# A change to a kernel

A Trainium2 kernel in raw Bass. Each change is traced through the code before it is run; then its result is given, and at the end why.

## The inputs

From the reference program:

~~~python
D_MODEL = 1024
BATCH = 1
SEQ = 2048
DEPTH = 1
DEC_BATCH = 8
DEC_SEQ = 16
PAST_LEN = 1024
CHUNK = 64
MIX = D_MODEL
HEAD_DIM = 64
N_ATT_HEADS = 8
D_ATT = N_ATT_HEADS * HEAD_DIM
POOL_WINDOWS = (2, 4, 8, 16)
POOL_GROUP = 64
D_POOL = POOL_GROUP * len(POOL_WINDOWS)
POOL_STATE = max(POOL_WINDOWS) - 1
CONV_GROUP = 64
N_CONV_GROUPS = 4
D_CONV = CONV_GROUP * N_CONV_GROUPS
CONV_W = 3
Q_BLOCK = 128
EPS = 1e-6
IN_SPLITS = (D_POOL, D_POOL, D_ATT, D_ATT, D_ATT, D_ATT, N_ATT_HEADS, D_CONV, D_CONV, D_CONV, D_CONV)
IN_COLS = 2 * D_POOL + 4 * D_ATT + N_ATT_HEADS + 4 * D_CONV
kernel_name = "hybrid_pool_fox_shortconv_stream_step"
_drawn_inputs = setup_inputs
def setup_inputs(seed: int = 0) -> dict:
    key = jax.random.key(seed)
    ks = jax.random.split(key, 20)
    f32 = jnp.float32
    x_prompt = jax.random.normal(ks[0], (BATCH, SEQ, D_MODEL), f32)
    x_sample = jax.random.normal(ks[1], (DEC_BATCH, DEC_SEQ, D_MODEL), f32)
    cache_k = jax.random.normal(ks[2], (DEPTH, DEC_BATCH, PAST_LEN, N_ATT_HEADS, HEAD_DIM), f32)
    cache_v = jax.random.normal(ks[3], (DEPTH, DEC_BATCH, PAST_LEN, N_ATT_HEADS, HEAD_DIM), f32)
    cache_logf = jax.nn.log_sigmoid(3.0 + jax.random.normal(ks[4], (DEPTH, DEC_BATCH, PAST_LEN, N_ATT_HEADS), f32))
    state_pool = jax.random.normal(ks[5], (DEPTH, DEC_BATCH, POOL_STATE, D_POOL), f32)
    state_conv = jax.random.normal(ks[6], (DEPTH, DEC_BATCH, CONV_W - 1, D_CONV), f32)
    norm_g = 1.0 + 0.1 * jax.random.normal(ks[7], (DEPTH, D_MODEL), f32)
    w_in = jax.random.normal(ks[8], (DEPTH, D_MODEL, IN_COLS), f32) * D_MODEL ** -0.5
    b_f = 3.0 + 0.1 * jax.random.normal(ks[9], (DEPTH, N_ATT_HEADS), f32)
    q_norm_g = 1.0 + 0.1 * jax.random.normal(ks[10], (DEPTH, HEAD_DIM), f32)
    k_norm_g = 1.0 + 0.1 * jax.random.normal(ks[11], (DEPTH, HEAD_DIM), f32)
    pool_w = jax.random.normal(ks[12], (DEPTH, len(POOL_WINDOWS), POOL_GROUP, POOL_GROUP), f32) * POOL_GROUP ** -0.5
    pool_scale = 1.0 + 0.1 * jax.random.normal(ks[13], (DEPTH, D_POOL), f32)
    conv_w = jax.random.normal(ks[14], (DEPTH, CONV_W, D_CONV), f32) * CONV_W ** -0.5
    w_out = jax.random.normal(ks[15], (DEPTH, MIX, D_MODEL), f32) * (0.5 * MIX ** -0.5)
    return {"x_prompt": x_prompt, "x_sample": x_sample,
            "cache_k": cache_k, "cache_v": cache_v, "cache_logf": cache_logf,
            "state_pool": state_pool, "state_conv": state_conv,
            "norm_g": norm_g, "w_in": w_in, "b_f": b_f, "q_norm_g": q_norm_g, "k_norm_g": k_norm_g,
            "pool_w": pool_w, "pool_scale": pool_scale, "conv_w": conv_w, "w_out": w_out}
def setup_inputs(seed=0):
    import zlib
    import numpy as np
    out = dict(_drawn_inputs(seed))
    spreads = {}
    factors = {'cache_logf': 7.407, 'q_norm_g': 8.0, 'pool_scale': 4.273}
    for name, (base, spread) in spreads.items():
        noise = np.random.default_rng([zlib.crc32(name.encode()), seed]).standard_normal(out[name].shape)
        drawn = base * np.exp(spread * noise) if base else spread * noise
        out[name] = __import__('jax').numpy.asarray(drawn.astype(out[name].dtype))
    for name, factor in factors.items():
        out[name] = (out[name] * factor).astype(out[name].dtype)
    return out
~~~

## The kernel

This version passes the check below. Parts that the changes do not touch are left out, as marked.

~~~python
from collections import namedtuple
from contextlib import ExitStack
import concourse.bass as bass
from concourse import mybir
F32 = mybir.dt.float32
F32R = mybir.dt.float32r
BF16 = mybir.dt.bfloat16
ALU = mybir.AluOpType
ACT = mybir.ActivationFunctionType
AX_X = mybir.AxisListType.X
P = 128
D = 1024
KT = D // P
SEQ = 2048
PT = SEQ // P
NB, NQ, PAST = 8, 16, 1024
H, HD = 8, 64
DA = H * HD
NT = PT + 1
DP = DC = 256
POOL_WINDOWS = (2, 4, 8, 16)
HIST = 15
CONV_W = 3
EPS = 1e-6
Q0 = 2 * DP
CA = 4 * DA + H
C0 = Q0 + CA
MASKED = 1e38
ARENA = 212320
def wait_some(eng, sem, count):
    if not isinstance(count, int) or count > 0:
        eng.wait_ge(sem, count)
class Plan:
    def __init__(self, nc, ctx, size):
        self.nc, self.ctx, self.size = nc, ctx, size
        self.arena = ctx.enter_context(nc.sbuf_tensor("arena", [P, size // 4], F32))
        self.base = nc.sbuf_base - size
        self.psum = ctx.enter_context(nc.psum_tensor("banks", [P, 8, 512], F32))
class Part:
    def __init__(self, plan, stage):
        self.plan, self.stage = plan, stage
    def at(self, offset, name, shape, dt=F32):
        size = 2 if dt == BF16 else 4
        for d in shape[1:]:
            size *= d
        assert offset % 32 == 0 and offset + size <= self.plan.size, (name, offset, size)
        return self.plan.nc.alloc_sbuf_tensor_at(f"{self.stage}_{name}", shape, dt, offset=self.plan.base + offset)
    def banks(self, first, end):
        return self.plan.psum[:, first:end, :]
    def sem(self, name):
        return self.plan.ctx.enter_context(self.plan.nc.semaphore(f"{self.stage}_{name}"))
Input = namedtuple("Input", "sp pool act dve pe chunk_dead mix_landed states_landed")
PromptAttention = namedtuple("PromptAttention", "sp pool act dve pe stores_landed scores_dead outputs_gated")
SampleAttention = namedtuple("SampleAttention", "sp pool act dve pe scores_done first_values_done values_done "
                                                "rows_split probabilities_turned stores_landed")
OutputProjection = namedtuple("OutputProjection", "sp act dve pe")
def input_stage(plan, ident, x_prompt, x_sample, norm_g, w_in, q_norm_g, k_norm_g, b_f, cache_logf,
                pool_w, pool_scale, conv_w, state_pool, state_conv,
                new_k, new_v, new_k_s, new_v_s, q_all, gate_all, f_all, f_t_all, new_logf, new_logf_s,
                new_pool, new_conv, new_pool_s, new_conv_s, mix_all):
    GATE, VAL, KEY, QRY, POOL, CONV0, CONV1 = range(7)
    HALF = (DA + H) // 2
    G_REST = DA - HALF
    WIDTH = 2 * HALF
    NRAW = 4
    NBANK = 4
    NOUT = 4
    LAST_T = NT - 1
    TOK = NT * P
    T = 3 * P
    NCK = PT // 3
    TS = PAST // P
    def first_unit(ph):
        return (0, 2 * NT, 3 * NT, 4 * NT, 5 * NT, 5 * NT + 4 * (NCK + 1), 5 * NT + 8 * (NCK + 1))[ph]
    def unit(ph, t, part=0):
        if ph == GATE:
            return 2 * t + part
        return first_unit(ph) + (4 * t + part if ph >= POOL else t)
    N_UNITS = first_unit(CONV1) + 4 * (NCK + 1)
    def emptied_by(u):
        if u < first_unit(VAL):
            return "dve" if u % 2 else "act"
        if u < first_unit(POOL):
            return "act" if u < first_unit(KEY) else "dve"
        if u < first_unit(CONV0):
            return "act"
        return "dve" if (u - first_unit(CONV0)) % 4 in (1, 2) else "act"
    def emptied(u):
        return sum(emptied_by(n) == emptied_by(u) for n in range(u + 1))
    EMPTIED = [emptied(u) for u in range(N_UNITS)]
    m = Part(plan, "in")
    def chunk_tokens(c):
        return T if c < NCK else 2 * P
    xt_hi = [m.at(24576 * c, f"xt_hi{c}", [P, KT, chunk_tokens(c)], F32R) for c in range(NCK + 1)]
    xt_lo = [m.at(24576 * c + 4 * KT * chunk_tokens(c), f"xt_lo{c}", [P, KT, chunk_tokens(c)], F32R)
             for c in range(NCK + 1)]
    w_hi = m.at(139264, "w_hi", [P, KT, WIDTH], F32R)
    w_lo = m.at(155904, "w_lo", [P, KT, WIDTH], F32R)
    w_raw = m.at(172544, "w_raw", [P, NRAW, WIDTH])
    g_in = m.at(180864, "g_in", [P, KT])
    qk_g = m.at(180896, "qk_g", [P, 2, HD])
# ... lines 102 to 114 left out
    R = 191136
# ... lines 116 to 208 left out
    ROWS_AT = {GATE: Q0 + 3 * DA, VAL: Q0 + 2 * DA, KEY: Q0 + DA, QRY: Q0}
    def w_cols(ph):
        return WIDTH if ph == GATE else DA
    def wait_freed(eng, u):
        if u >= 0:
            eng.wait_ge(act_took if emptied_by(u) == "act" else dve_took, EMPTIED[u])
    def tile_of(buf, t):
        return buf[t // 3][:, :, t % 3 * P:(t % 3 + 1) * P]
    def slot(ph, t):
        n = NT * ph + t
        return n % NOUT, n // NOUT
    def columns(c):
        return [(False, 0, P), (True, P, NQ)] if c == NCK else [(False, 0, T)]
    def cut(buf, in_streams, start, lo, hi):
        if not in_streams:
            return buf[:, start + lo:start + hi]
        return buf[:, start:start + NB * NQ].rearrange("p (b t) -> p b t", b=NB)[:, :, lo:hi]
    def mix_slot(n):
        return n % 4, n // 4
    N_MIX = 4 * (NCK + 1)
# ... lines 229 to 242 left out
        def load_x(t):
            if t >= 2:
                sp.wait_ge(xt_ps, 2 * (t - 2) + 2)
            rows = x_prompt[t * P:(t + 1) * P, :] if t < PT else x_sample
            sp.dma_start(x[:, t % 2, :], rows).then_inc(x_in[t % 2], 16)
# ... lines 248 to 263 left out
        def store_mix(n):
            at, _ = mix_slot(n)
            half, j, c = (0, n % 2, n // 2) if n < 2 * (NCK + 1) else (1, *divmod(n - 2 * (NCK + 1), NCK + 1))
            sp.wait_ge(mixed, n + 1)
            sp.dma_start(mix_all[2 * half + j][:, c * T:c * T + chunk_tokens(c)],
                         mix[:, at, 0:chunk_tokens(c)]).then_inc(mix_stored[at], 16)
        def load_first_rows(ph):
            for k in range(NRAW):
                load_w(KT * ph + k)
        def load_other_rows(ph):
            for k in range(NRAW, KT):
                load_w(KT * ph + k)
# ... lines 276 to 410 left out
    def on_act(act, after_chunk):
        def square_x(t):
            act.wait_ge(x_in[t % 2], 16 * (t // 2 + 1))
            if t:
                act.wait_ge(x_sq, t)
            if t >= 2:
                act.wait_ge(x_rs, 2 * (t - 2) + 2)
            act.activation(ps_y[:, :, :].rearrange("p b n -> p (b n)"), x[:, t % 2, :], ACT.Square,
                           accum_out=x_ss[:, t % 2:t % 2 + 1]).then_inc(x_sq, 1)
        def split_xt(t):
            for b in range(2):
                act.wait_ge(xt_ps, 2 * t + b + 1)
                act.activation(tile_of(xt_hi, t)[:, 4 * b:4 * b + 4, :],
                               ps_x[:, b, :].rearrange("p (k n) -> p k n", n=P), ACT.Copy).then_inc(xt_h, 1)
        def split_w(n):
            ph, k = n // KT, n % KT
            act.wait_ge(w_loaded[n % NRAW], 16 * (n // NRAW + 1))
            if ph and k < KT - 1:
                act.wait_ge(w_used, (KT - 1) * (ph - 1) + k + 1)
            elif ph:
                act.wait_ge(proj, first_unit(ph))
            act.activation(w_hi[:, k, 0:w_cols(ph)], w_raw[:, n % NRAW, 0:w_cols(ph)], ACT.Copy,
                           scale=g_in[:, k:k + 1]).then_inc(w_hi_done, 1)
        def wait_out(ph, t):
            at, use = slot(ph, t)
            if use:
                act.wait_ge(stored[at], 16 * use)
        def gate(t):
            wait_out(GATE, t)
            at, u = slot(GATE, t)[0], unit(GATE, t)
            act.wait_ge(proj, u + 1)
            act.activation(out[:, at, 0:HALF], ps[:, u % NBANK, 0:HALF], ACT.Silu).then_inc(act_took, 1)
            act.wait_ge(proj, u + 2)
            act.activation(out[:, at, HALF:DA], ps[:, (u + 1) % NBANK, 0:G_REST], ACT.Silu).then_inc(gate_done, 1)
        def value(t):
            wait_out(VAL, t)
            v = unit(VAL, t)
            act.wait_ge(proj, v + 1)
            act.activation(out[:, slot(VAL, t)[0], :], ps[:, v % NBANK, :], ACT.Copy).then_inc(act_took, 1)
        def square_qk(ph, t):
            i, v = NT * (ph - KEY) + t, unit(ph, t)
            act.wait_ge(proj, v + 1)
            if i >= 2:
                act.wait_ge(qk_ss, i - 1)
            else:
                act.wait_ge(t_copied, 3)
            act.activation(ps_y[:, i % 2, :], ps[:, v % NBANK, :], ACT.Square).then_inc(qk_sq, 1)
        square_x(0)
        square_x(1)
        act.wait_ge(norm_g_in, 16)
        split_w(0)
        split_xt(0)
        split_w(1)
        split_xt(1)
        split_w(2)
        split_w(3)
        split_w(4)
        square_x(2)
        for k in (5, 6, 7):
            split_w(k)
        split_xt(2)
        gate(0)
        for t in range(2, NT):
            if t + 1 < NT:
                square_x(t + 1)
            gate(t - 1)
            if t + 1 < NT:
                split_xt(t + 1)
        for k in range(KT):
            split_w(KT * VAL + k)
        gate(LAST_T)
        value(0)
        act.wait_ge(z_done, 2)
        act.activation(mag[:, :, :], mag[:, :, :], ACT.Exp, scale=-1.0).then_inc(soft, 1)
        act.wait_ge(soft, 1)
        act.activation(mag[:, :, :], mag[:, :, :], ACT.Ln, bias=1.0).then_inc(soft, 1)
        for t in range(1, LAST_T):
            value(t)
        for k in range(KT):
            split_w(KT * KEY + k)
        value(LAST_T)
        for ph in (KEY, QRY):
            for t in range(LAST_T):
                square_qk(ph, t)
            for k in range(KT):
                split_w(KT * (ph + 1) + k)
            square_qk(ph, LAST_T)
        def channels(c, v, dst_rows, dst_streams, func):
            act.wait_ge(proj, v + 1)
            for in_streams, col, t in columns(c):
                src = cut(ps[:, v % NBANK, :], in_streams, col, 0, t)
                done = act.activation(dst_streams if in_streams else dst_rows, src, func)
            done.then_inc(act_took, 1)
        act.wait_ge(f_stored, 64)
        for c in range(NCK + 1):
            n = P if c == NCK else T
            for j in range(2):
                if c:
                    act.wait_ge(chunk_end, 2 * (c - 1) + j + 1)
                channels(c, unit(POOL, c, 2 * j), u[:, j, HIST:HIST + n], us[:, j, :, HIST:HIST + NQ], ACT.Copy)
# ... lines 511 to 514 left out
                    act.wait_ge(mixed, 2 * (c - 1) + j + 1)
                channels(c, unit(POOL, c, 2 * j + 1), gate_p[:, j, 0:n], cut(gate_p[:, j, :], True, P, 0, NQ), ACT.Silu)
        act.wait_ge(pool_mm, 2 * (NCK + 1))
        for j in range(2):
            ph = CONV0 + j
            for c in range(NCK + 1):
                n = P if c == NCK else T
                if c:
                    act.wait_ge(dve_took, EMPTIED[unit(ph, c - 1, 1)])
                elif j:
                    act.wait_ge(dve_took, EMPTIED[unit(CONV0, NCK, 1)])
                channels(c, unit(ph, c, 0), c_in[:, 0:n], cut(c_in, True, P, 0, NQ), ACT.Copy)
                if c == NCK and j == 0:
                    for k in range(KT):
                        split_w(KT * CONV1 + k)
                done = 2 * (NCK + 1) + (NCK + 1) * j + c
                if c or j:
                    act.wait_ge(mixed, done)
                channels(c, unit(ph, c, 3), gate_c[:, 0:n], cut(gate_c, True, P, 0, NQ), ACT.Silu)
                if j:
                    after_chunk(c)
    def on_dve(dve):
        def norm_x(t):
            dve.wait_ge(x_rs, 2 * t + 2)
            dve.tensor_scalar(x[:, t % 2, :], x[:, t % 2, :], x_rstd[:, t % 2:t % 2 + 1], None,
                              ALU.mult).then_inc(x_norm, 1)
        def split_xt(t):
            for b in range(2):
                dve.wait_ge(xt_h, 2 * t + b + 1)
                part = tile_of(xt_hi, t)[:, 4 * b:4 * b + 4, :]
                dve.tensor_tensor(tile_of(xt_lo, t)[:, 4 * b:4 * b + 4, :],
                                  ps_x[:, b, :].rearrange("p (k n) -> p k n", n=P), part.bitcast(F32),
                                  ALU.subtract).then_inc(xt_l, 1)
        def split_w(n):
            ph, k = n // KT, n % KT
            cols = slice(0, w_cols(ph))
            dve.wait_ge(w_hi_done, n + 1)
            dve.scalar_tensor_tensor(w_lo[:, k, cols], w_raw[:, n % NRAW, cols], g_in[:, k:k + 1],
                                     w_hi[:, k, cols].bitcast(F32), ALU.mult,
                                     ALU.subtract).then_inc(w_lo_done, 1)
        def logits(t):
            v = unit(GATE, t, 1)
            dve.wait_ge(gate_done, t + 1)
            dve.tensor_copy(fl_raw[:, t, :], ps[:, v % NBANK, G_REST:HALF]).then_inc(dve_took, 1)
        norm_x(0)
        norm_x(1)
        dve.wait_ge(norm_g_in, 16)
        split_w(0)
        split_xt(0)
        split_w(1)
        split_xt(1)
        split_w(2)
        split_w(3)
        split_w(4)
        norm_x(2)
        for k in (5, 6, 7):
            split_w(k)
        split_xt(2)
        logits(0)
        for t in range(2, NT):
            if t + 1 < NT:
                norm_x(t + 1)
            logits(t - 1)
            if t + 1 < NT:
                split_xt(t + 1)
        for k in range(KT):
            split_w(KT * VAL + k)
        logits(LAST_T)
        dve.wait_ge(bias_in, 16)
        dve.wait_ge(dve_took, EMPTIED[unit(GATE, LAST_T, 1)])
        dve.tensor_tensor(z_f[:, :, :], fl_raw[:, :, :],
                          bias[:, :].rearrange("p (o h) -> p o h", o=1).to_broadcast([P, NT, H]),
                          ALU.add).then_inc(z_done, 1)
        dve.wait_ge(z_done, 1)
        dve.scalar_tensor_tensor(mag[:, :, :], z_f[:, :, :], -1.0, z_f[:, :, :], ALU.mult,
                                 ALU.max).then_inc(z_done, 1)
        dve.wait_ge(soft, 2)
        dve.scalar_tensor_tensor(logf[:, :, :], z_f[:, :, :], 0.0, mag[:, :, :], ALU.min,
                                 ALU.subtract).then_inc(logf_done, 1)
        dve.memset(carry[:, 0, :], 0.0).then_inc(chain, 1)
        dve.memset(carry_s[:, 0, :], 0.0).then_inc(chain, 1)
        dve.wait_ge(sums_p, 1)
        dve.wait_ge(sums_s, 1)
        done = 2
        for t in range(1, PT):
            dve.wait_ge(chain, done)
            dve.tensor_tensor(carry[:, t, :], ps_x[:, 0, P + (t - 1) * H:P + t * H], carry[:, t - 1, :],
                              ALU.add).then_inc(chain, 1)
            done += 1
            if t <= TS:
                dve.tensor_tensor(carry_s[:, t, :], ps_x[:, 1, (t - 1) * NB * H:t * NB * H], carry_s[:, t - 1, :],
                                  ALU.add).then_inc(chain, 1)
                done += 1
        dve.wait_ge(chain, done)
        dve.tensor_tensor(f_p[:, :], ps_x[:, 0, 0:P], carry[:, :, :].rearrange("p t h -> p (t h)"),
                          ALU.add).then_inc(f_ready, 1)
        dve.wait_ge(sums_s, 2)
# ... lines 612 to 662 left out
        def link(ins):
            linked[0] += 1
            ins.then_inc(steps_v, 1)
            dve.wait_ge(steps_v, linked[0])
# ... lines 667 to 681 left out
                    def w(buf, lo, hi, part=slice(0, P)):
                        return buf[part, :, lo:hi]
                else:
                    uu, a, b = u[:, j, :], s_a, s_b
                    def w(buf, lo, hi, part=slice(0, P)):
                        return buf[part, lo:hi]
# ... lines 688 to 711 left out
        def wait_mix(n):
            at, use = mix_slot(n)
            if use:
                dve.wait_ge(mix_stored[at], 16 * use)
            else:
                for i in range(NOUT):
                    dve.wait_ge(stored[i], 16 * NT)
            return at
# ... lines 720 to 759 left out
                    def tap(k):
                        return zs[:, j, :, k:k + t] if in_streams else z[:, k:k + t]
# ... lines 762 to 799 left out
        def by_rows(u, t, k, c0, n):
            for q, (xa, wa) in enumerate(((xt_hi, w_hi), (xt_hi, w_lo), (xt_lo, w_hi))):
                mm = pe.matmul(ps[:, u % NBANK, 0:n], tile_of(xa, t)[:, k, :], wa[:, k, c0:c0 + n],
                               start=(k == 0 and q == 0), stop=(k == KT - 1 and q == 2))
            return mm
        def by_channels(u, c, k, c0):
            for q, (wa, xa) in enumerate(((w_hi, xt_hi), (w_hi, xt_lo), (w_lo, xt_hi))):
                mm = pe.matmul(ps[:, u % NBANK, 0:chunk_tokens(c)], wa[:, k, c0:c0 + P], xa[c][:, k, :],
                               start=(k == 0 and q == 0), stop=(k == KT - 1 and q == 2))
            return mm
        def warm(count):
            for n in range(count):
                pe.transpose(ps[:, 0, 0:P], ident[:, :], ident[:, :])
# ... lines 813 to 878 left out
        def pool_product(c, j):
            pe.wait_ge(pool_ready, 2 * c + j + 1)
            if c:
                pe.wait_ge(mixed, 2 * (c - 1) + j + 1)
            n = chunk_tokens(c)
            pe.matmul(ps_x[:, j, 0:n], pw[:, j, :], pooled[:, j, 0:n], start=True, stop=True).then_inc(pool_mm, 1)
# ... lines 885 to 912 left out
        def turn_ends(bank, at, rows, r):
            for j in range(2):
                mm = pe.transpose(ps_y[0:r, bank, at + j * P:at + (j + 1) * P], rows(j), ident[:, :])
            mm.then_inc(ends_t, 1)
# ... lines 917 to 936 left out
    def chunk_dead(eng, c):
        eng.wait_ge(proj, unit(CONV1, c, 3) + 1)
    def mix_landed(eng):
        for i in range(4):
            eng.wait_ge(mix_stored[i], 16 * (N_MIX // 4))
    def states_landed(eng):
        eng.wait_ge(states_out, 64)
    return Input(on_sp, on_pool, on_act, on_dve, on_pe, chunk_dead, mix_landed, states_landed)
def prompt_attention(plan, source, ident, q_all, k_all, v_all, gate_all, f_all, att_all):
    NJ = PT
    BLK = 8
    def e_chunks(j):
        return [(b, min(BLK, j + 1 - b)) for b in range(0, j + 1, BLK)]
    def quads(j):
        return [(b, min(4, j + 1 - b)) for b in range(0, j + 1, 4)]
    def e_before(j):
        return sum(len(e_chunks(n)) for n in range(j))
    def q_before(j):
        return sum(len(quads(n)) for n in range(j))
    NE, NQD, NG, NPREP = e_before(NJ), q_before(NJ), NJ // 2, 12
    NSLOT = 5
    NQC = 5
    NOB = 4
    PREP0 = 4
    AHEAD = 3
    LAG = 4
    KIND_K, KIND_QH, KIND_QL = range(3)
    def first_steps(c):
        return range(NPREP * (c - 3) // 3, NPREP * (c - 2) // 3) if c >= 3 else range(0)
    def prep_at(h, j):
        return [(h + 1, j - PREP0)] if h + 1 < H and PREP0 <= j < PREP0 + NPREP else []
    TURN_USE, PREP_USE = {}, {}
# ... lines 969 to 979 left out
    USER = {n: ("t", key) for key, n in TURN_USE.items()} | {n: ("p", key) for key, n in PREP_USE.items()}
# ... lines 981 to 1037 left out
    def tile_after(h, j, n):
        if j + n < NJ:
            return h, j + n
        return None if h == H - 1 else (h + 1, j + n - NJ)
    def scores_of(j):
        return s_ring[j % (AHEAD + 1)]
    def pair_ended(h, j, lag):
        if j >= lag:
            return h, (j - lag) // 2
        return None if h == 0 else (h - 1, (j - lag) // 2 + NG)
    def after(eng, sem, count):
        if count > 0:
            eng.wait_ge(sem, count)
    def on_sp(sp, first, following):
        def rows_of(src, h, t0, t1):
            return src[t0 * P:t1 * P, h * HD:(h + 1) * HD].rearrange("(t p) d -> p t d", p=P)
        def load_qk(h):
            par = h % 2
            if h >= 2:
                sp.wait_ge(split_done, (h - 1) * NPREP)
            for raw, src in ((k_raw, k_all), (q_raw, q_all)):
                sp.dma_start(raw[par][:, :, :], rows_of(src, h, 0, NJ)).then_inc(qk_in[par], 16)
        def load_v(h):
            if h:
                sp.wait_ge(vs_done, h)
            sp.dma_start(v_raw[:, :, :], rows_of(v_all, h, 0, NJ)).then_inc(v_in, 16)
        def load_f(h, c0, c1):
            sp.dma_start(f_b[h % 2][:, c0 * P:c1 * P].rearrange("p (t j) -> p t j", j=P),
                         f_all.rearrange("(t h) j -> h t j", h=H)[h:h + 1, c0:c1, :]
                         .rearrange("o t j -> (o t) j").partition_broadcast(P)).then_inc(f_in[h % 2], 16)
        def load_gates(h):
            if h >= 2:
                sp.wait_ge(gr_done, (h - 1) * NG)
            sp.dma_start(g_raw[h % 2][:, :, :], rows_of(gate_all, h, 0, NJ)).then_inc(g_in[h % 2], 16)
        def store(h, g):
            n = h * NG + g
            sp.wait_ge(ob_done, n + 1)
            sp.dma_start(att_all[2 * g * P:(2 * g + 2) * P, h * HD:(h + 1) * HD].rearrange("(t p) d -> p t d", p=P),
                         ob[:, n % NOB, :, :]).then_inc(stored[n % NOB], 16)
# ... lines 1077 to 1114 left out
        def high(dst, src):
            return pool.tensor_scalar(dst, src, 1.0, 0.0, ALU.mult, ALU.add)
# ... lines 1117 to 1148 left out
        def split_v(h):
            pool.wait_ge(v_in, 16 * (h + 1))
            high(vs[h % 2][:, :, 0, :], v_raw[:, :, :]).then_inc(v_hi, 1)
            pool.wait_ge(v_hi, h + 1)
            pool.tensor_tensor(vs[h % 2][:, :, 1, :], v_raw[:, :, :], vs[h % 2][:, :, 0, :].bitcast(F32),
                               ALU.subtract).then_inc(vs_done, 1)
# ... lines 1155 to 1223 left out
        def copy_output(h, g):
            act.wait_ge(pv_done, h * NG + g + 1)
            after(act, o_turned, h * NG + g - 1)
            act.activation(o_t[:, g % 2, :], ps_o[g % 2][:, 0:2 * P], ACT.Copy).then_inc(o_copied, 1)
# ... lines 1228 to 1323 left out
    def on_pe(pe, first_of):
        def free_bank(use):
# ... lines 1326 to 1333 left out
            return use % 3
        def prep(h, s):
            pe.wait_ge(split_done, h * NPREP + s + 1)
            at = free_bank(PREP_USE[h, s])
            for t in range(4):
                mm = pe.transpose(ps_t[:, at, t * P:(t + 1) * P].bitcast(F32R),
                                  split[:, (h * NPREP + s) % NSLOT, t, :, :].rearrange("p s d -> p (s d)"),
                                  ident_r[:, :])
            mm.then_inc(prep_t, 1)
# ... lines 1343 to 1366 left out
        def values(h, g, blocks):
            for k in blocks:
                if k == 0:
                    after(pe, gated, h * NG + g - 1)
                if k == 0 and g == 0:
                    pe.wait_ge(vs_done, h + 1)
                if k % 4 == 0:
                    pe.wait_ge(lo_done, h * NQD + q_before(2 * g + 1) + k // 4 + 1)
                if k == 2 * g + 1:
                    pe.wait_ge(zeroed, h * NG + g + 1)
                v = vs[h % 2][:, k, :, :].rearrange("p s d -> p (s d)")
                pe.matmul(ps_o[g % 2][:, 0:2 * P], v, pt_hi[g % 2][:, k, :], start=(k == 0), stop=False)
                mm = pe.matmul(ps_o[g % 2][:, 0:2 * P], v, pt_lo[g % 2][:, k, :], start=False, stop=(k == 2 * g + 1))
                if k == 2 * g + 1:
                    mm.then_inc(pv_done, 1)
        def turn_output(h, g):
            pe.wait_ge(o_copied, h * NG + g + 1)
            for t in range(2):
                mm = pe.transpose(ps_o[g % 2][:, t * P:(t + 1) * P], o_t[:, g % 2, t * P:(t + 1) * P], ident[:, :])
            mm.then_inc(o_turned, 1)
        if first_of is not None:
            if first_of == 3:
                pe.wait_ge(consts, 5)
            for s in first_steps(first_of):
                prep(0, s)
            return
        for j in range(AHEAD):
            score(0, j, 0)
        for h in range(H):
            for j in range(NJ):
                for step in prep_at(h, j):
                    prep(*step)
                nxt = tile_after(h, j, AHEAD)
                n_turn = len(quads(j))
# ... lines 1401 to 1421 left out
        turn_output(H - 1, NG - 1)
    def stores_landed(eng):
        for n in range(NOB):
            eng.wait_ge(stored[n], 16 * H * NG // NOB)
    def scores_dead(eng):
        eng.wait_ge(s_taken, H * NQD)
    def outputs_gated(eng):
        eng.wait_ge(gated, H * NG)
    return PromptAttention(on_sp, on_pool, on_act, on_dve, on_pe, stores_landed, scores_dead, outputs_gated)
def sample_attention(plan, prompt, ident, q_all, cache_k, cache_v, new_k, new_v, gate_all, f_t_all, att_all):
    TC = PAST // P
    TILES = [range(0, 3), range(3, 6), range(6, 9)]
    WID = [3 * P, 3 * P, 2 * P + NQ]
    OFF = [0, 3 * P, 6 * P]
    NC_ = len(TILES)
    NP = H // 2
    KB = NC_ * NP
    PB = [range(0, 4), range(4, 8), range(8, 9)]
    ROW = 640
# ... lines 1441 to 1497 left out
    pv_done = m.sem("values_done")
    out_step = m.sem("output_steps")
    o_done = m.sem("o_done")
    o_stored = [m.sem(f"o_stored{i}") for i in range(2)]
    gates_in = m.sem("gates_loaded")
    def count(b, par, unit):
        return (b - par) * (unit // 2) + unit
    def on_sp(sp, step, weights):
        def by_head(rows, b):
            return rows[SEQ + b * NQ:SEQ + (b + 1) * NQ, :].rearrange("q (h d) -> h q d", d=HD)
        def load_k(b, par):
            sp.dma_start(k_c[par][:, 0:TC, :],
                         cache_k[b * PAST:(b + 1) * PAST, :].rearrange("(t p) d -> p t d", p=P)).then_inc(k_in[par], 16)
            sp.dma_start(k_c[par][0:NQ, TC, :], new_k[b * NQ:(b + 1) * NQ, :]).then_inc(k_in[par], 16)
        def load_f(b, par):
            for part in range(2):
                sp.dma_start(f_s[part * H:(part + 1) * H, par, :].bitcast(F32),
                             f_t_all[b * H + part * NB * H:(b + 1) * H + part * NB * H, 0:PAST + NQ]).then_inc(f_in[par], 16)
        def load_v(b):
            sp.dma_start(v_c[:, :, :],
                         cache_v[b * PAST:(b + 1) * PAST, :].rearrange("(t p) d -> p t d", p=P)).then_inc(v_in, 16)
            sp.dma_start(v_n[0:NQ, :], new_v[b * NQ:(b + 1) * NQ, :]).then_inc(v_in, 16)
        def store(b, par):
            sp.wait_ge(o_done, b + 1)
            sp.dma_start(by_head(att_all, b), o[:, par, :]).then_inc(o_stored[par], 16)
        if step == "rows_dead":
# ... lines 1524 to 1620 left out
    def k_banks(b, c):
        return [(b * KB + c * NP + n, n) for n in range(NP)]
    def on_act(act, weights):
        def high_k(b, c):
            for at, n in k_banks(b, c):
                act.wait_ge(k_turned, at + 1)
                act.activation(kt_hi[:, c, n, 0:WID[c]], ps_k[:, n % 2, 0:WID[c]], ACT.Copy).then_inc(kt_h, 1)
# ... lines 1628 to 1655 left out
    def on_dve(dve, weights):
# ... lines 1657 to 1668 left out
        def low_k(b, c):
            for at, n in k_banks(b, c):
                dve.wait_ge(kt_h, at + 1)
                dve.tensor_tensor(kt_lo[:, c, n, 0:WID[c]], ps_k[:, n % 2, 0:WID[c]],
                                  kt_hi[:, c, n, 0:WID[c]].bitcast(F32), ALU.subtract).then_inc(kt_l, 1)
        def low_v(b, par, quarter):
            if quarter == 0:
                dve.wait_ge(vh_done, b + 1)
            tiles = slice(quarter * TC // 4, (quarter + 1) * TC // 4)
            dve.tensor_tensor(v_lo[par][:, tiles, :], v_c[:, tiles, :], v_hi[par][:, tiles, :].bitcast(F32),
                              ALU.subtract).then_inc(vl_done, 1)
        def low_p(b, part):
            for n in part:
                tiles = PB[n]
                dve.wait_ge(p_h, b * 3 + n + 1)
                rows = P if n < 2 else NQ
                tt = slice(tiles[0], tiles[-1] + 1)
                src = ps_p[0:rows, n % 2, 0:len(tiles) * P].rearrange("p (t r) -> p t r", r=P)
                dve.tensor_tensor(p_lo[0:rows, tt, :], src, p_hi[0:rows, tt, :].bitcast(F32),
                                  ALU.subtract).then_inc(p_l, 1)
        def minima(b, par, c):
            dve.wait_ge(scored, b * NC_ + c + 1)
            dve.tensor_reduce(low[:, par, c:c + 1], ps_s[c][:, 0:WID[c]], AX_X, ALU.min).then_inc(chunk_min, 1)
        def output(b, par):
            dve.wait_ge(exp_done, b * NC_ + NC_)
            dve.tensor_reduce(rsum[:, par, 3:4], rsum[:, par, 0:3], AX_X, ALU.add).then_inc(out_step, 1)
            dve.wait_ge(out_step, b * 5 + 1)
            dve.reciprocal(rsum[:, par, 3:4], rsum[:, par, 3:4]).then_inc(out_step, 1)
            dve.wait_ge(out_step, b * 5 + 2)
            dve.tensor_scalar(own_inv[:, :], own[:, :], rsum[:, par, 3:4], None, ALU.mult).then_inc(out_step, 1)
            dve.wait_ge(out_step, b * 5 + 3)
            dve.wait_ge(pv_done, b + 1)
            dve.tensor_tensor(o_own[par][:, :, :], ps_o[:, :].rearrange("p (h d) -> p h d", h=H),
                              own_inv[:, :].rearrange("p (h o) -> p h o", o=1).to_broadcast([P, H, HD]),
                              ALU.mult).then_inc(out_step, 1)
            dve.wait_ge(out_step, b * 5 + 4)
            dve.tensor_reduce(o_sum[:, :], o_own[par][:, :, :].rearrange("p h d -> p d h"), AX_X,
                              ALU.add).then_inc(out_step, 1)
            dve.wait_ge(out_step, b * 5 + 5)
            dve.wait_ge(o_stored[par], count(b, par, 16))
            dve.tensor_tensor(o[:, par, :], o_sum[:, :], q_in[:, b * HD:(b + 1) * HD],
                              ALU.mult).then_inc(o_done, 1)
        low_k(0, 0)
        low_k(0, 1)
        for b in range(NB):
            par = b % 2
            low_k(b, 2)
            minima(b, par, 0)
            if b:
                low_p(b - 1, (0, 1))
            if b + 1 < NB:
                low_k(b + 1, 0)
            minima(b, par, 1)
            if b:
                low_p(b - 1, (2,))
            if b + 1 < NB:
                low_k(b + 1, 1)
            minima(b, par, 2)
            dve.wait_ge(chunk_min, b * NC_ + NC_)
            dve.tensor_reduce(low[:, par, 3:4], low[:, par, 0:3], AX_X, ALU.min).then_inc(row_min, 1)
            for quarter in range(4):
                low_v(b, par, quarter)
            if b:
                output(b - 1, 1 - par)
            else:
                dve.wait_ge(gates_in, 16 * (NB - 2))
        low_p(NB - 1, (0, 1, 2))
        weights(lambda: output(NB - 1, 1))
    def on_pe(pe, transposes):
        prompt.scores_dead(pe)
        pe.wait_ge(q_loaded, 16)
        for n in range(NP):
            mm = pe.transpose(ps_s[0][:, n * P:(n + 1) * P], q_in[:, n * P:(n + 1) * P], ident[:, :])
        mm.then_inc(q_turned, 1)
        def turn_k(b, par, c, n):
            if n == 0 and c == 0:
                pe.wait_ge(k_in[par], count(b, par, 32))
            wait_some(pe, kt_l, b * KB + c * NP + n - 1)
            for at, t in enumerate(TILES[c]):
                rows = P if t < TC else NQ
                mm = pe.transpose(ps_k[:, n % 2, at * P:at * P + rows],
                                  k_c[par][0:rows, t, n * P:(n + 1) * P], ident[0:rows, 0:rows])
            mm.then_inc(k_turned, 1)
        def score(b, par, c, ahead):
            out = ps_s[c][:, 0:WID[c]]
            if c == 0:
                pe.wait_ge(f_in[par], count(b, par, 32))
                pe.wait_ge(qz_done, 2 * b + 2)
            wait_some(pe, exp_done, NC_ * b - (NC_ - 1 - c))
            pe.matmul(out, sel[:, :], f_s[:, par, OFF[c]:OFF[c] + WID[c]], start=True, stop=False)
            if c == NC_ - 1:
                pe.matmul(ps_s[c][:, 2 * P:2 * P + NQ], ident_b[:, :], mask_b[:, :], start=False, stop=False)
            for n in range(NP):
                pe.wait_ge(kt_l, b * KB + c * NP + n + 1)
                z = slice(n * P, (n + 1) * P)
                for q, (qa, ka) in enumerate(((qz_hi, kt_hi), (qz_lo, kt_hi), (qz_hi, kt_lo))):
                    mm = pe.matmul(out, qa[:, par, z], ka[:, c, n, 0:WID[c]], start=False,
                                   stop=(n == NP - 1 and q == 2))
                if n == NP - 1:
                    mm.then_inc(scored, 1)
                ahead(n)
        def turn_p(b, par, part):
            if b == 0:
                prompt.outputs_gated(pe)
            if part[0] == 0:
                pe.wait_ge(exp_done, b * NC_ + NC_)
            for n in part:
                tiles = PB[n]
                wait_some(pe, p_l, b * 3 + max(n - 1, 0))
                for at, t in enumerate(tiles):
                    w = P if t < TC else NQ
                    mm = pe.transpose(ps_p[0:w, n % 2, at * P:(at + 1) * P], p[par][:, t * P:t * P + w], ident[:, :])
                mm.then_inc(p_turned, 1)
        def values(b, par):
            wait_some(pe, o_done, b)
            pe.wait_ge(vl_done, 4 * b + 4)
            pe.wait_ge(vn_done, b + 1)
            for n, tiles in enumerate(PB):
                pe.wait_ge(p_l, b * 3 + n + 1)
                for t in tiles:
                    rows = P if t < TC else NQ
                    for q, (pa, va) in enumerate(((p_hi, v_hi), (p_lo, v_hi), (p_hi, v_lo))):
                        mm = pe.matmul(ps_o[:, :], pa[0:rows, t, :], va[par][0:rows, t, :],
                                       start=(t == 0 and q == 0), stop=(t == TC and q == 2))
            mm.then_inc(pv_done, 1)
        for c in range(2):
            for n in range(NP):
                turn_k(0, 0, c, n)
        pe.wait_ge(rounded, 4)
        pe.wait_ge(made, 14)
        pe.wait_ge(q_copied, 1)
        for b in range(NB):
            par = b % 2
            after = b + 1 < NB
            score(b, par, 0, lambda n: turn_k(b, par, 2, n))
            if b:
                turn_p(b - 1, 1 - par, (0, 1))
            score(b, par, 1, (lambda n: turn_k(b + 1, 1 - par, 0, n)) if after else (lambda n: None))
            if b:
                turn_p(b - 1, 1 - par, (2,))
            score(b, par, 2, (lambda n: turn_k(b + 1, 1 - par, 1, n)) if after else (lambda n: None))
            if b:
                values(b - 1, 1 - par)
        turn_p(NB - 1, 1, (0, 1, 2))
        transposes()
        values(NB - 1, 1)
    def scores_done(eng):
        eng.wait_ge(scored, NB * NC_)
    def first_values_done(eng):
        eng.wait_ge(pv_done, NB - 1)
    def values_done(eng):
        eng.wait_ge(pv_done, NB)
    def rows_split(eng):
        eng.wait_ge(vl_done, 4 * NB)
        eng.wait_ge(vn_done, NB)
    def probabilities_turned(eng):
        eng.wait_ge(p_turned, 3 * NB)
    def stores_landed(eng):
        for par in range(2):
            eng.wait_ge(o_stored[par], 16 * (NB // 2 + 1))
    return SampleAttention(on_sp, on_pool, on_act, on_dve, on_pe, scores_done, first_values_done, values_done,
                           rows_split, probabilities_turned, stores_landed)
def output_projection(plan, first, prompt, sample, ident, w_out, x_prompt, x_sample, att_all, mix_all, y_prompt, y_sample):
    NM = 4
    NL = 3
    rows_of = [0, 1, 6, 7, 2, 3, 4, 5]
    NCH = D // 512
    m = Part(plan, "op")
    HALF = KT // 2
    w_raw = [m.at(n, f"w_raw{n}", [P, HALF, D]) for n in (0, 24576)]
    w_hi = [m.at(n, f"w_hi{n}", [P, HALF, D], F32R) for n in (49152, 136320)]
    w_lo = [m.at(n, f"w_lo{n}", [P, HALF, D], F32R) for n in (73728, 154752)]
    mt_hi = [m.at(n, f"mt_hi{n}", [P, 2 * NM, P], F32R) for n in (92160, 67584)]
    mt_lo = [m.at(n, f"mt_lo{n}", [P, 2 * NM, P], F32R) for n in (96320, 43008)]
    x = m.at(105600, "x", [P, NL, D])
    att = m.at(122880, "att", [P, NL, DA])
    mix = m.at(129024, "mix", [P, NL, NM, P])
    y = m.at(173184, "y", [P, 2, D])
    ps = [[m.banks(n, n + 1)[:, 0, :] for n in pair] for pair in ((2, 4), (5, 6))]
    ps_t = m.banks(0, 2)
    w_in_sem = [m.sem(f"w_loaded{i}") for i in range(HALF)]
    w_hi_done = m.sem("w_hi_done")
    w_lo_done = m.sem("w_lo_done")
    x_in = [m.sem(f"x_loaded{i}") for i in range(NL)]
    mixed_in = [m.sem(f"mixed_loaded{i}") for i in range(NL)]
    turned = m.sem("attention_transposed")
    hi_done = m.sem("hi_done")
    lo_done = m.sem("lo_done")
    proj = m.sem("chunk_projected")
    y_done = m.sem("y_done")
    stored = [m.sem(f"stored{i}") for i in range(2)]
    def on_sp(sp, step):
        def load(t):
            at = t % NL
            if t >= NL:
                sp.wait_ge(lo_done, 2 * (t - NL) + 2)
            sp.dma_start(att[:, at, :], att_all[t * P:(t + 1) * P, :]).then_inc(mixed_in[at], 16)
            sp.dma_start(mix[:, at, :, :],
                         mix_all.rearrange("m p t -> p m t")[:, :, t * P:(t + 1) * P]).then_inc(mixed_in[at], 16)
            if t >= NL:
                sp.wait_ge(y_done, NCH * (t - NL) + NCH)
            rows = x_prompt[t * P:(t + 1) * P, :] if t < PT else x_sample
            sp.dma_start(x[:, at, :], rows).then_inc(x_in[at], 16)
        def load_w(half):
            for n in range(HALF):
                if half:
                    sp.wait_ge(w_in_sem[n], 16)
                k = rows_of[HALF * half + n]
                sp.dma_start(w_raw[half][:, n, :], w_out[k * P:(k + 1) * P, :]).then_inc(w_in_sem[n], 16)
        if step == 0:
            load_w(0)
        elif step == 1:
            load_w(1)
            first.mix_landed(sp)
            prompt.stores_landed(sp)
            sample.scores_done(sp)
            sample.rows_split(sp)
            load(0)
        elif step == 2:
            for t in range(1, NL):
                load(t)
        else:
            for t in range(NL, NT):
                if t == NT - 1:
                    sample.stores_landed(sp)
                load(t)
            for i in range(2):
                sp.wait_ge(stored[i], 16 * (PT // 2 + 1 - i))
    def on_act(act, step):
        def split_w(half):
            for n in range(HALF):
                act.wait_ge(w_in_sem[n], 16 * half + 16)
                act.activation(w_hi[half][:, n, :], w_raw[half][:, n, :], ACT.Copy).then_inc(w_hi_done, 1)
        def prep(t):
            if t >= 2:
                act.wait_ge(proj, NCH * (t - 2) + NCH)
            act.wait_ge(mixed_in[t % NL], 32 * (t // NL + 1))
            act.activation(mt_hi[t % 2][:, 0:NM, :], mix[:, t % NL, :, :], ACT.Copy).then_inc(hi_done, 1)
            act.wait_ge(turned, t + 1)
            act.activation(mt_hi[t % 2][:, NM:2 * NM, :].rearrange("p m t -> p (m t)"), ps_t[:, t % 2, :],
                           ACT.Copy).then_inc(hi_done, 1)
        def store(t):
            act.wait_ge(y_done, NCH * t + NCH)
            rows = y_prompt[t * P:(t + 1) * P, :] if t < PT else y_sample
            act.dma_start(rows, y[:, t % 2, :]).then_inc(stored[t % 2], 16)
        if step == "weights":
            split_w(0)
            return
        prep(0)
        sample.first_values_done(act)
        split_w(1)
        sample.values_done(act)
        for t in range(1, NT):
            prep(t)
            if t >= 2:
                store(t - 2)
        store(NT - 2)
        store(NT - 1)
    def on_dve(dve, last_sample_output):
        def prep(t):
            dve.wait_ge(hi_done, 2 * t + 1)
            dve.tensor_tensor(mt_lo[t % 2][:, 0:NM, :], mix[:, t % NL, :, :], mt_hi[t % 2][:, 0:NM, :].bitcast(F32),
                              ALU.subtract).then_inc(lo_done, 1)
            dve.wait_ge(hi_done, 2 * t + 2)
            dve.tensor_tensor(mt_lo[t % 2][:, NM:2 * NM, :].rearrange("p m t -> p (m t)"), ps_t[:, t % 2, :],
                              mt_hi[t % 2][:, NM:2 * NM, :].rearrange("p m t -> p (m t)").bitcast(F32),
                              ALU.subtract).then_inc(lo_done, 1)
        def add_x(t, c):
            if c == 0:
                dve.wait_ge(x_in[t % NL], 16 * (t // NL + 1))
                if t >= 2:
                    dve.wait_ge(stored[t % 2], 16 * (t // 2))
            dve.wait_ge(proj, NCH * t + c + 1)
            cols = slice(c * 512, (c + 1) * 512)
            dve.tensor_tensor(y[:, t % 2, cols], ps[t % 2][c], x[:, t % NL, cols],
                              ALU.add).then_inc(y_done, 1)
        def split_w(half):
            for n in range(HALF):
                dve.wait_ge(w_hi_done, HALF * half + n + 1)
                dve.tensor_tensor(w_lo[half][:, n, :], w_raw[half][:, n, :], w_hi[half][:, n, :].bitcast(F32),
                                  ALU.subtract).then_inc(w_lo_done, 1)
        prep(0)
        split_w(0)
        split_w(1)
        last_sample_output()
        sample.values_done(dve)
        prep(1)
        for t in range(NT):
            add_x(t, 0)
            add_x(t, 1)
            if t + 2 < NT:
                prep(t + 2)
    def on_pe(pe, step):
        def prep(t):
            pe.wait_ge(mixed_in[t % NL], 32 * (t // NL + 1))
            if t >= 2:
                pe.wait_ge(lo_done, 2 * (t - 2) + 2)
            for n in range(NM):
                mm = pe.transpose(ps_t[:, t % 2, n * P:(n + 1) * P], att[:, t % NL, n * P:(n + 1) * P], ident[:, :])
            mm.then_inc(turned, 1)
        def multiply(t, c, n):
            for q, (ma, wa) in enumerate(((mt_hi, w_hi), (mt_hi, w_lo), (mt_lo, w_hi))):
                mm = pe.matmul(ps[t % 2][c], ma[t % 2][:, n, :], wa[n // HALF][:, n % HALF, c * 512:(c + 1) * 512],
                               start=(n == 0 and q == 0), stop=(n == 2 * NM - 1 and q == 2))
            return mm
        if step == "transposes":
            prep(0)
            prep(1)
            return
        pe.wait_ge(lo_done, 1)
        for n in range(2 * NM):
            if n == NM:
                pe.wait_ge(lo_done, 2)
            pe.wait_ge(w_lo_done, n + 1)
            for c in range(NCH):
                mm = multiply(0, c, n)
                if n == 2 * NM - 1:
                    mm.then_inc(proj, 1)
        prep(2)
        for t in range(1, NT):
            pe.wait_ge(lo_done, 2 * t + 2)
            if t >= 2:
                pe.wait_ge(y_done, NCH * (t - 2) + NCH)
            for c in range(NCH):
                for n in range(2 * NM):
                    mm = multiply(t, c, n)
                mm.then_inc(proj, 1)
                if c == 0 and 3 <= t + 2 < NT:
                    prep(t + 2)
    return OutputProjection(on_sp, on_act, on_dve, on_pe)
def encoder_layer(nc, x_prompt, x_sample, cache_k, cache_v, cache_logf, state_pool, state_conv, norm_g, w_in, b_f,
                  q_norm_g, k_norm_g, pool_w, pool_scale, conv_w, w_out,
                  y_prompt, y_sample, new_k, new_v, new_logf, new_pool, new_conv,
                  new_k_s, new_v_s, new_logf_s, new_pool_s, new_conv_s):
    def scratch(name, shape, dt=F32):
        return nc.dram_tensor(f"scratch_{name}", shape, dt, kind="Internal").ap()
    rows = NT * P
    q_all = scratch("q", (rows, DA))
    gate_all = scratch("gate", (rows, DA))
    f_all = scratch("f", (P, P))
    f_t_all = scratch("f_t", (2 * NB * H, PAST + P))
    mix_all = scratch("mix", (4, P, rows))
    att_all = scratch("att", (rows, DA))
    with ExitStack() as ctx:
        ident = ctx.enter_context(nc.sbuf_tensor("ident", [P, P], F32))
        plan = Plan(nc, ctx, ARENA)
        first = input_stage(plan, ident, x_prompt, x_sample, norm_g, w_in, q_norm_g, k_norm_g, b_f, cache_logf,
                            pool_w, pool_scale, conv_w, state_pool, state_conv,
                            new_k, new_v, new_k_s, new_v_s, q_all, gate_all, f_all, f_t_all, new_logf, new_logf_s,
                            new_pool, new_conv, new_pool_s, new_conv_s, mix_all)
        prompt = prompt_attention(plan, first, ident, q_all, new_k, new_v, gate_all, f_all, att_all)
        sample = sample_attention(plan, prompt, ident, q_all, cache_k, cache_v, new_k_s, new_v_s, gate_all, f_t_all,
                                  att_all)
        last = output_projection(plan, first, prompt, sample, ident, w_out, x_prompt, x_sample, att_all, mix_all,
                                 y_prompt, y_sample)
        block = ctx.enter_context(nc.Block())
        @block.sync
        def _(sp):
            first.sp(sp, lambda: prompt.sp(sp, True, None))
            prompt.sp(sp, False, lambda step: sample.sp(sp, step, None))
            sample.sp(sp, None, lambda step: last.sp(sp, step))
            last.sp(sp, None)
            first.states_landed(sp)
        @block.gpsimd
        def _(pool):
            first.pool(pool)
            prompt.pool(pool, lambda step: sample.pool(pool, step))
            sample.pool(pool, None)
        @block.scalar
        def _(act):
            first.act(act, lambda c: prompt.act(act, c))
            prompt.act(act, None)
            sample.act(act, lambda: last.act(act, "weights"))
            last.act(act, None)
        @block.vector
        def _(dve):
            first.dve(dve)
            prompt.dve(dve)
            sample.dve(dve, lambda finish: last.dve(dve, finish))
        @block.tensor
        def _(pe):
            first.pe(pe, lambda c: prompt.pe(pe, c))
            prompt.pe(pe, None)
            sample.pe(pe, lambda: last.pe(pe, "transposes"))
            last.pe(pe, None)
_INS = [("x_prompt", (SEQ, D)), ("x_sample", (NB * NQ, D)), ("cache_k", (NB * PAST, DA)),
# ... lines 2055 to 2058 left out
_OUTS = [((SEQ, D), (1, SEQ, D)), ((NB * NQ, D), (NB, NQ, D)),
# ... lines 2060 to 2063 left out
def kernel(**inputs):
# ... lines 2065 to 2069 left out
    for name, shape in _INS:
        arrays[f"in_{name}_dram"] = _np.ascontiguousarray(inputs[name]).reshape(shape)
        args.append(nc.dram_tensor(f"in_{name}_dram", shape, F32, kind="ExternalInput").ap())
    for i, (shape, _) in enumerate(_OUTS):
        args.append(nc.dram_tensor(f"out_{i}_dram", shape, F32, kind="ExternalOutput").ap())
# ... lines 2075 to 2078 left out
~~~

## The check

Each version is built for the chip and then run in the instruction-level simulator with its race detector on. The run must end, and the outputs must be finite and agree with the reference within bounds. A version can fail by a data race, a semaphore race, a deadlock, NaN or inf, wrong values, a read of memory that it has not written, or a refusal by the build. The simulator fills memory that was never written with NaN and refuses most reads of bytes that still belong to an earlier tile.

## Change 1, to the kernel above

~~~diff
--- before.py
+++ after.py
@@ -52,7 +52,7 @@
 Input = namedtuple("Input", "sp pool act dve pe chunk_dead mix_landed states_landed")
 PromptAttention = namedtuple("PromptAttention", "sp pool act dve pe stores_landed scores_dead outputs_gated")
 SampleAttention = namedtuple("SampleAttention", "sp pool act dve pe scores_done first_values_done values_done "
-                                                "rows_split probabilities_turned stores_landed")
+                                                "rows_split own_rows_summed probabilities_turned stores_landed")
 OutputProjection = namedtuple("OutputProjection", "sp act dve pe")
 def input_stage(plan, ident, x_prompt, x_sample, norm_g, w_in, q_norm_g, k_norm_g, b_f, cache_logf,
                 pool_w, pool_scale, conv_w, state_pool, state_conv,
@@ -457,11 +457,11 @@
             act.activation(ps_y[:, i % 2, :], ps[:, v % NBANK, :], ACT.Square).then_inc(qk_sq, 1)
         square_x(0)
         square_x(1)
+        split_xt(0)
+        split_xt(1)
         act.wait_ge(norm_g_in, 16)
         split_w(0)
-        split_xt(0)
         split_w(1)
-        split_xt(1)
         split_w(2)
         split_w(3)
         split_w(4)
@@ -558,11 +558,11 @@
             dve.tensor_copy(fl_raw[:, t, :], ps[:, v % NBANK, G_REST:HALF]).then_inc(dve_took, 1)
         norm_x(0)
         norm_x(1)
+        split_xt(0)
+        split_xt(1)
         dve.wait_ge(norm_g_in, 16)
         split_w(0)
-        split_xt(0)
         split_w(1)
-        split_xt(1)
         split_w(2)
         split_w(3)
         split_w(4)
@@ -1728,11 +1728,13 @@
             dve.tensor_reduce(low[:, par, 3:4], low[:, par, 0:3], AX_X, ALU.min).then_inc(row_min, 1)
             for quarter in range(4):
                 low_v(b, par, quarter)
+            if b == NB - 1:
+                low_p(b, (0, 1))
             if b:
                 output(b - 1, 1 - par)
             else:
                 dve.wait_ge(gates_in, 16 * (NB - 2))
-        low_p(NB - 1, (0, 1, 2))
+        low_p(NB - 1, (2,))
         weights(lambda: output(NB - 1, 1))
     def on_pe(pe, transposes):
         prompt.scores_dead(pe)
@@ -1780,7 +1782,7 @@
                     mm = pe.transpose(ps_p[0:w, n % 2, at * P:(at + 1) * P], p[par][:, t * P:t * P + w], ident[:, :])
                 mm.then_inc(p_turned, 1)
         def values(b, par):
-            wait_some(pe, o_done, b)
+            wait_some(pe, out_step, 5 * (b - 1) + 4)
             pe.wait_ge(vl_done, 4 * b + 4)
             pe.wait_ge(vn_done, b + 1)
             for n, tiles in enumerate(PB):
@@ -1821,13 +1823,15 @@
     def rows_split(eng):
         eng.wait_ge(vl_done, 4 * NB)
         eng.wait_ge(vn_done, NB)
+    def own_rows_summed(eng):
+        eng.wait_ge(out_step, 5 * (NB - 1))
     def probabilities_turned(eng):
         eng.wait_ge(p_turned, 3 * NB)
     def stores_landed(eng):
         for par in range(2):
             eng.wait_ge(o_stored[par], 16 * (NB // 2 + 1))
     return SampleAttention(on_sp, on_pool, on_act, on_dve, on_pe, scores_done, first_values_done, values_done,
-                           rows_split, probabilities_turned, stores_landed)
+                           rows_split, own_rows_summed, probabilities_turned, stores_landed)
 def output_projection(plan, first, prompt, sample, ident, w_out, x_prompt, x_sample, att_all, mix_all, y_prompt, y_sample):
     NM = 4
     NL = 3
@@ -1914,6 +1918,7 @@
         if step == "weights":
             split_w(0)
             return
+        sample.own_rows_summed(act)
         prep(0)
         sample.first_values_done(act)
         split_w(1)
@@ -1973,8 +1978,8 @@
             return mm
         if step == "transposes":
             prep(0)
-            prep(1)
             return
+        prep(1)
         pe.wait_ge(lo_done, 1)
         for n in range(2 * NM):
             if n == NM:
~~~

### Trace

1. Hunks in order.
- The `SampleAttention` fields gain `own_rows_summed`.
- Input stage, `on_act`: `split_xt(0)` and `split_xt(1)` move ahead of `norm_g_in` and `split_w(0)`. This touches `ps_x`, `xt_hi`, `xt_ps`, `xt_h`.
- Input stage, `on_dve`: the same move. This touches `xt_lo`, `xt_l`.
- Sample `on_dve`: for b = 7, `low_p(7, (0, 1))` goes before `output(6)`, and the tail keeps `(2,)`. This touches `p_lo`, `ps_p`, `p_l`.
- Sample `on_pe`: `values` waits on `out_step` at `5*(b-1)+4` instead of `o_done` at b. This guards `ps_o`.
- `own_rows_summed` is defined as `out_step` >= 35 and returned in field position.
- Projection `on_act`: that wait is placed before `prep(0)`.
- Projection `on_pe`: `prep(1)` moves from the "transposes" step to after `values(7)`. This touches `ps_t` bank 1, `mixed_in[1]`, `turned`.

2. Namedtuple. Fields end `rows_split own_rows_summed probabilities_turned stores_landed`, and the constructor passes the same order. Every use in the projection is by name. Closed.

3. Input stage: can the earlier `split_xt` form a cycle? ACT runs `square_x(0)`, `square_x(1)`, then waits `xt_ps` 1, 2, 3, 4. DVE runs `norm_x(0)`, `norm_x(1)`, then waits `xt_h` 1 to 4. ACT's `split_xt(0)` needs only PE's transposes of tile 0, which need `x_norm` 1. DVE then frees the two `ps_x` banks through `xt_l` 1, 2, and PE can turn tile 1. `norm_x(1)` precedes both calls, so tile 1 is normalised without any weight.
The remaining question is whether PE waits on a weight between turning tile 0 and tile 1. PE's start is left out. What is printed: `NBANK = 4` equals the two units each of tiles 0 and 1, and all eight weight splits precede `gate(0)`. That fits turning both tiles first, but does not prove it. No printed line shows a cycle.

4. Input stage: do the moved instructions lose a wait? `g_in` is read only in `split_w`, still after `act.wait_ge(norm_g_in, 16)` and the DVE twin. `split_xt` reads `ps_x` and writes `xt_hi`; its own `xt_ps` wait moved with it. DVE's reads of `xt_hi` and `ps_x` follow `xt_h`, so ACT and DVE stay apart on each bank. `split_w(2)` on both engines keeps its own waits. SP's `load_x(2)` waits `xt_ps` 2, which depends on no split of w.

5. `values`: does the new count free `ps_o`? Each `output` adds five to `out_step`; step four is the `tensor_tensor` that reads `ps_o`. For b = 0 the count is -1, and `wait_some` skips it. For b = 1 it is 4, the fourth step of `output(0)`. For b = 4 it is 19, the fourth step of `output(3)`. For b = 7 it is 34, the fourth step of `output(6)`. Can a later increment stand in for a missing one? No: all are DVE's, and each step waits for its predecessor (`b * 5 + 1` up to `+ 5`), with `output(b)` starting after `output(b-1)` reached `5*b`. The fifth step reads only `o_own`, not PSUM.

6. Who relied on `pv_done` carrying `o_done`? `first_values_done` and `values_done` gate ACT's `split_w(1)` and `prep(1)`. Before, `pv_done` 8 implied `o_done` 7; now it implies `out_step` 34. ACT, however, waits `out_step` 35 before both. What 35 leaves open is only the last multiply of `output(6)`: it reads `o_sum` and `q_in` and writes `o[:, 0]`. `output(7)` uses `o_sum`, `q_in` and the same `o` tensor later, after DVE's `prep(0)`, so the projection's early buffers cannot lie on these two inputs. `store(6)` also reads `o[:, 0]` with no ACT wait on it. SP's left-out waits may differ, and are not guessed at.

7. `low_p(7, (0, 1))` before `output(6)`: a deadlock? At b = 7, DVE first runs `low_p(6, (2,))`, giving `p_l` 21, then `low_v` giving `vl_done` 32. It then waits `p_h` 22 and 23. PE ends b = 7 with `values(6)`, needing `p_l` 21, `vl_done` 28 and `out_step` 29; the last comes from `output(5)`, in DVE's iteration b = 6. PE then runs `turn_p(7, (0, 1, 2))`: `exp_done` 24, `p_l` 21 for n = 0 and 1, and 22 for n = 2. Parts 0 and 1 are therefore turned without `output(6)`. DVE makes `p_l` 22, 23, then runs `output(6)`, which needs `pv_done` 7 (done) and `o_stored[0]` at `count(6, 0, 16)` = 64, met through the store of b = 4. PE's n = 2 needs only 22. `values(7)` gets `p_l` 24 from the tail call and 34 from `output(6)`. It closes on PE and DVE. ACT's `high_p` order relative to `weights` is left out; a cycle there would need SP's weight load to sit behind `store(6)`.

8. Does `low_p(7, (0, 1))` overwrite `p_lo` while `values(6)` reads it? Earlier, `output(6)` had waited `pv_done` 7 on DVE. Now DVE's route is `p_h` 22, produced for data that PE turned at `p_turned` 22. Those transposes come after `values(6)` in PE's program, and the Trainium skill states that matmuls start and complete in program order, with an engine-attached increment firing on completion. The lines of `high_p` are left out, but it copies `ps_p` that PE must first have filled. Likely ordered.

9. What else did `p_l` 22 imply? Formerly `p_l` 22 meant `output(6)` was finished, so ACT's last `high_p` and everything after was behind it. That is lost. ACT's `prep(0)` writes `mt_hi[0]`, bytes 92160 to 96256; the new `sample.own_rows_summed(act)` waits 35, so reads of `o_own[0]` have ended. DVE's `mt_lo[0]` write is later on the same engine, with `out_step` 35 waited. The remaining ACT write before that wait is `split_w(0)` into 49152 to 65536. Does that range hold `o_own[0]`? The sample layout is left out. `output(7)` runs after `split_w(0)`, so nothing it uses can be there; only `o_own[0]` is in question, and the change places its guard at `prep(0)`.

10. Does the new ACT wait hang? 35 comes from `output(6)`, whose needs are in step 7 and include nothing that ACT issues after this wait. DVE's own `prep(0)` comes later.

11. `prep(1)` moved. "transposes" now waits `mixed_in[0]` only; `prep(1)` waits `mixed_in[1]` after `values(7)`, a later point on the same queue. `turned` still rises tile 0, 1, 2. `prep(2)` still follows it and waits `lo_done` 2. ACT's `first_values_done` does not need tile 1. `multiply(0, ...)` writes banks 2 and 4 after `lo_done` 1, which follows all `low_p` calls on DVE. Nothing broken.

12. Weighing. No fault follows from printed lines. The riskiest new access is DVE's early `p_lo` write, closed by `dve.wait_ge(p_h, b * 3 + n + 1)` with PE's order behind it; next is ACT's `mt_hi[0]`, closed by `eng.wait_ge(out_step, 5 * (NB - 1))`. What stays open is ACT's `weights` place and its left-out `high_p`, SP's waits around `store(6)`, the range of `o_own[0]`, and PE's start order. The forecast is a pass.

Verdict before the run: it passes the check (chance of passing: 80 in 100).

### Result

The version passed the check. It also gave the right result on a Trainium2 chip.

## Why change 1 passed

A near version failed with a data race:

~~~text
RaceCondition: Single-core race (core 0)
WRITE(op_mt_hi92160_190) without proper synchronization with prior op READ(sa_o_own92160_168) which is DVE instruction #1985, but this WRITE is only synchronized with DVE instructions through #1979.
Prior Instruction I-8651 : DVE TensorReduce wait:S[sa_output_steps]>=34 out=[dt.float32@sa_o_sum_173_set:[[64, 128], [1, 64]]] in=[dt.float32@sa_o_own92160_168_set:[[512, 128], [1, 64], [64, 8]]] op=AluOpType.add axis=AxisListType.X  update:S[sa_output_steps]++1
[cut]
~~~

From that version to this one:

~~~diff
--- before.py
+++ after.py
@@ -53,5 +53,5 @@
 PromptAttention = namedtuple("PromptAttention", "sp pool act dve pe stores_landed scores_dead outputs_gated")
 SampleAttention = namedtuple("SampleAttention", "sp pool act dve pe scores_done first_values_done values_done "
-                                                "rows_split probabilities_turned stores_landed")
+                                                "rows_split own_rows_summed probabilities_turned stores_landed")
 OutputProjection = namedtuple("OutputProjection", "sp act dve pe")
 def input_stage(plan, ident, x_prompt, x_sample, norm_g, w_in, q_norm_g, k_norm_g, b_f, cache_logf,
@@ -1824,4 +1824,6 @@
         eng.wait_ge(vl_done, 4 * NB)
         eng.wait_ge(vn_done, NB)
+    def own_rows_summed(eng):
+        eng.wait_ge(out_step, 5 * (NB - 1))
     def probabilities_turned(eng):
         eng.wait_ge(p_turned, 3 * NB)
@@ -1830,5 +1832,5 @@
             eng.wait_ge(o_stored[par], 16 * (NB // 2 + 1))
     return SampleAttention(on_sp, on_pool, on_act, on_dve, on_pe, scores_done, first_values_done, values_done,
-                           rows_split, probabilities_turned, stores_landed)
+                           rows_split, own_rows_summed, probabilities_turned, stores_landed)
 def output_projection(plan, first, prompt, sample, ident, w_out, x_prompt, x_sample, att_all, mix_all, y_prompt, y_sample):
     NM = 4
@@ -1917,4 +1919,5 @@
             split_w(0)
             return
+        sample.own_rows_summed(act)
         prep(0)
         sample.first_values_done(act)
~~~

The place that could most easily break is bytes 92160 onward. `mt_hi[0]` sits there in the projection, and the message shows `sa_o_own92160` on the same bytes. The reading instruction waits for `output_steps` 34 and raises it to 35, so it is the last reduce of `output(6)`: steps 31 to 35.

In the earlier passing kernel, `low_p(NB - 1, (0, 1, 2))` ran after `output(6)`, so `p_l` 22 could not come before step 35. PE turns the last part of batch 7 only at `p_l` 22. ACT's work on that part, whose lines are left out, likely carried the order to `prep(0)`.

This change makes `p_l` 22 and 23 before `output(6)`. The near version has that move without a replacement wait, and its ACT write into `mt_hi[0]` was ordered only "through #1979" while the read is #1985. Counting back over five `output(6)` steps and one `low_p`, #1979 is likely the `low_p` that gives `p_l` 22.

The rule comes from the code and the message: an engine's write into reused bytes that another engine has read needs a wait reaching the last read. `sample.own_rows_summed(act)` supplies it before `prep(0)`, with `eng.wait_ge(out_step, 5 * (NB - 1))`, that is 35. It does not hang: `output(6)` needs nothing that ACT issues after this wait, and the run ended.

The trace in hindsight. The forecast was right. Step 9 decided it: it found that `p_l` 22 no longer implies `output(6)`, and that the new wait at 35 guards `mt_hi[0]`. 

The message settles one doubt of step 9: `o_own[0]` begins at 92160, so it is outside the 49152 to 65536 of `split_w(0)`. The simulator and chip passes leave no hang from PE's left-out start order (step 3) or from ACT's place for `weights` (step 7). Step 8 rested on the left-out `high_p`, step 3 on unseen PE lines, and step 6 left SP's wait around `store(6)` open; the simulator's race detector reported nothing there.

To carry over. When work is moved ahead of a block on one engine, list what other engines inferred about that block from the moved work's semaphore. For each buffer later reused at those bytes, check that a wait now reaches the block's last read.
